# A change to a kernel

A Trainium2 kernel in raw Bass. Each change is traced through the code before it is run; then its result is given, and at the end why.

## The inputs

From the reference program:

~~~python
D_MODEL = 1024
BATCH = 1
SEQ = 256
DEPTH = 1
DEC_BATCH = 8
DEC_SEQ = 1
PAST_LEN = 256
PAGE_SIZE = 128
HEAD_DIM = 64
NSA_HEADS = 8
NSA_KV_HEADS = 2
NSA_GROUP = NSA_HEADS // NSA_KV_HEADS
CMP_BLOCK = 32
CMP_STRIDE = 16
CMP_HIDDEN = 256
SEL_BLOCK = 64
N_SEL = 8
WINDOW = 512
NSA_Q_BLOCK = 64
MOBA_HEADS = 8
MOBA_BLOCK = 256
MOBA_TOPK = 3
MOBA_Q_BLOCK = 32
N_EXPERTS = 32
TOP_K = 4
D_FF = D_MODEL
SWIGLU_LIMIT = 7.0
SWIGLU_ALPHA = 1.702
MOE_BLOCK = 128
ROPE_THETA = 10000.0
EPS = 1e-6
NEG = -1e30
POS_BIG = 1e30
kernel_name = 'nsa_moba_gated_hybrid_moe_step'
~~~

The reference program's inputs, by name, type and shape:

~~~text
x_prompt: float32 [1, 256, 1024]
x_sample: float32 [8, 1, 1024]
cache_nsa_cmp_k: float32 [20, 128, 2, 64]
cache_nsa_cmp_v: float32 [20, 128, 2, 64]
cache_nsa_sel_k: float32 [20, 128, 2, 64]
cache_nsa_sel_v: float32 [20, 128, 2, 64]
cache_nsa_win_k: float32 [8, 256, 2, 64]
cache_nsa_win_v: float32 [8, 256, 2, 64]
cache_moba_k: float32 [20, 128, 8, 64]
cache_moba_v: float32 [20, 128, 8, 64]
page_table: int32 [8, 2]
norm_attn: float32 [1024]
w_in: float32 [1024, 4888]
g_qa: float32 [64]
g_ka: float32 [3, 64]
g_kc: float32 [64]
cmp_pos_k: float32 [32, 64]
cmp_w1_k: float32 [2048, 256]
cmp_w2_k: float32 [256, 64]
cmp_pos_v: float32 [32, 64]
cmp_w1_v: float32 [2048, 256]
cmp_w2_v: float32 [256, 64]
g_qb: float32 [64]
g_kb: float32 [64]
w_up_a: float32 [512, 1024]
w_up_b: float32 [512, 1024]
w_out: float32 [1024, 1024]
norm_ffn: float32 [1024]
w_router: float32 [1024, 32]
b_router: float32 [32]
w_gu: float32 [32, 1024, 2048]
b_gu: float32 [32, 2048]
w_down: float32 [32, 1024, 1024]
b_down: float32 [32, 1024]
~~~

## The kernel

This version passes the check below. Parts that the changes do not touch are left out, as marked.

~~~python
from contextlib import ExitStack
import numpy as np
import concourse.bass as bass
from concourse import mybir
F32 = mybir.dt.float32
I32 = mybir.dt.int32
BF16 = mybir.dt.bfloat16
U32 = mybir.dt.uint32
ALU = mybir.AluOpType
ACT = mybir.ActivationFunctionType
X = mybir.AxisListType.X
P = 128
D = 1024
KC = D // P
SEQ = 256
DB = 8
TOK = SEQ + DB
NT = 3
# ... lines 19 to 23 left out
NSA_H, NSA_G, GRP = 8, 2, 4
MOBA_H = 8
KVA = NSA_G * HD
NC = 15
CST_R = 16
HID = 256
NEXP, TOPK = 32, 4
CAP = 64
# ... lines 32 to 34 left out
PASSES = NEXP + 1
# ... lines 36 to 41 left out
BLOCK_AT = [512, 1024, 0, 1304, 1816, 2328]
BLOCK_W = [512, 280, 512, 512, 512, 512]
GATES_AT = 2840
def constants():
# ... lines 46 to 50 left out
    half = HD // 2
# ... lines 52 to 76 left out
    passes = np.arange(PASSES)
# ... lines 78 to 92 left out
    at, cols = {}, 0
    for name, a in parts.items():
        n = int(np.prod(a.shape[1:]))
        at[name] = (cols, a.shape[1:])
        cols += n
    packed = np.concatenate([np.asarray(a, np.float32).reshape(P, -1) for a in parts.values()], 1)
    return at, np.ascontiguousarray(packed, dtype=np.float32)
def build(nc, t, const_at, const_w):
    ctx = ExitStack()
    with ctx:
        total = 53200
        arena = ctx.enter_context(nc.sbuf_tensor("arena", [P, total], F32))
        banks = ctx.enter_context(nc.psum_tensor("banks", [P, 8, 512], F32))
# ... lines 106 to 113 left out
        def at(offset, *dims):
            n = int(np.prod(dims))
            assert offset + n <= total, (offset, n)
            v = arena[:, offset:offset + n]
            if len(dims) == 1:
                return v
            names = "abcd"[:len(dims)]
            return v.rearrange(f"p ({' '.join(names)}) -> p {' '.join(names)}",
                               **{k: d for k, d in zip(names[1:], dims[1:])})
# ... lines 123 to 161 left out
        items = [proj_item(a, w) for a, w in zip(BLOCK_AT, BLOCK_W)]
# ... lines 163 to 166 left out
        KEYS, GATES, VALUES, UP_A, OUT_B, UP_B, OUT_A = len(items), len(items) + 4, len(items) + 8, len(items) + 12, len(items) + 13, len(items) + 14, len(items) + 15
# ... lines 168 to 176 left out
        def load_item(eng, n):
# ... lines 178 to 182 left out
            elif isinstance(item, tuple):
                _, names, pair = item
# ... lines 185 to 222 left out
        x_in, gain_in, n_root, n_scaled, n_turned = [sem(f"n_x{i}") for i in range(NT)], sem("n_gain"), sem("n_root"), sem("n_scaled"), sem("n_turned")
        n_sq, n_kept, n_clear = sem("n_sq"), [sem(f"n_kept{i}") for i in range(NT)], sem("n_clear")
# ... lines 225 to 236 left out
        K_CMP, K_WIN, Q_A, Q_B, K_B, V_B = range(6)
# ... lines 238 to 314 left out
        early, early_in = [at(out_at, 2 * D), at(d_at, 2 * D)], sem("early_in")
# ... lines 316 to 344 left out
        bias_parts = at(m_at + 3 * D, 3 * D // 2).bitcast(BF16)
        SPLIT = 3 * NEXP
# ... lines 347 to 360 left out
        def dense_loads(sp):
# ... lines 362 to 379 left out
            for q in range(3):
                rows = slice(NEXP * q, NEXP * q + NEXP)
                sp.dma_start(bias[rows, 0:2 * D], t["b_gu"]).then_inc(bias_in, 16)
                sp.dma_start(bias[rows, 2 * D:3 * D], t["b_down"]).then_inc(bias_in, 16)
# ... lines 384 to 406 left out
        def compress_pool(pool):
# ... lines 408 to 427 left out
            for step, less in enumerate(("less_first", "less_second", None)):
                nc.gpsimd.tensor_copy(bias_parts[0:SPLIT, :], bias[0:SPLIT, :]).then_inc(bias_split, 1)
# ... lines 430 to 433 left out
            nc.gpsimd.memset(acc, 0.0).then_inc(S["added"], 1)
        def copy_rows(eng, copy, e):
            eng.wait_ge(rope_done, 5)
            for job in range(e, 20, 2):
                eng.wait_ge(c_turned, job + 1)
                if job < 2:
                    eng.wait_ge(n_clear, CLEARED + 2)
                    pairs = rT[job][:, 18, :].rearrange("p (r c) -> p c r", c=CST_R)
                    copy(pairs[:, 0:2, :], banks[:, job % 4, 0:CST_R].rearrange("p (c r) -> p c r", r=8)).then_inc(c_out[e], 1)
                else:
                    i, q = cmp_jobs[job - 2]
                    pairs = rT[i][:, 2 * q:2 * q + 2, :].rearrange("p a (r c) -> p a c r", c=CST_R)
                    copy(pairs, banks[:, job % 4, 0:2 * P].rearrange("p (a c r) -> p a c r", a=NSA_G, r=8)).then_inc(c_out[e], 1)
        def copy_keys(eng, copy, jobs):
            for b in jobs:
# ... lines 449 to 451 left out
                copy(kT[b % 4], banks[:, b % 4, :]).then_inc(k_out[b % 2], 1)
        def compress_pe(pe):
# ... lines 454 to 470 left out
            for i in range(2):
# ... lines 472 to 475 left out
                for m in range(2):
                    for r in range(CST_R):
                        first = CST_R * (r % 8) + r // 8
# ... lines 479 to 483 left out
        def turn_keys(pe, b):
            n = KEYS + b // 2
            rows = cached_rows(n, b % 2)
# ... lines 487 to 529 left out
        def attend_pe(pe):
# ... lines 531 to 541 left out
                mm = nc.tensor.matmul(banks[:, 6, P * j:P * j + P], const("spread")[0:NC, j, :], vc_rows[0:NC, 0, :], start=True, stop=True)
# ... lines 543 to 596 left out
            def unit_values(u):
# ... lines 598 to 606 left out
                if kind == "moba":
                    for i, _, n, _ in blocks_of(units[u]):
                        for k in range(n // P):
                            for x in range(2):
                                mm = nc.tensor.matmul(bank[x][:, P * i:P * i + P], v_moba[:, k, P * j + 64 * x:P * j + 64 * x + 64],
                                                      probT[u % 2][x][:, P * tile:P * tile + P], start=(k == 0), stop=(k == n // P - 1),
                                                      tile_position=(0, 64 * x))
# ... lines 614 to 653 left out
            for half in range(2):
# ... lines 655 to 658 left out
                rows = [cached_rows(VALUES + b // 2, b % 2) for b in range(DB)]
# ... lines 660 to 711 left out
        def keep(eng, copy, x, u):
# ... lines 713 to 716 left out
            copy(probT[u % 2][x][:, 0:n], banks[:, B_T + x, 0:n]).then_inc(a_kept[x], 1)
        def attend_act(act):
# ... lines 719 to 723 left out
            nc.scalar.copy(kcT, banks[:, 7, 0:NC + 120]).then_inc(c_kept, 1)
            copy_keys(act, nc.scalar.copy, (6,))
            for i, (dst, src, rows) in enumerate(((p_nsa, banks[:, S_NSA, 0:257], P), (p_moba, banks[:, S_MOBA, 0:257], P), (p_cmp[0:64, :], p_cmp[0:64, :], 64))):
                act.wait_ge(d_min, i + 1)
                nc.scalar.activation(dst, src, ACT.Exp, scale=-1.0, bias=soft[0:rows, i:i + 1], accum_out=soft[0:rows, 4 + i:5 + i]).then_inc(d_exp, 1)
# ... lines 729 to 731 left out
            def gate(f):
                act.wait_ge(g_done, f + 1)
                nc.scalar.activation(sig[:, f, :], banks[:, B_GATE, 0:TOK], ACT.Tanh, scale=0.5).then_inc(g_sig, 1)
            for u in range(UNITS + 1):
# ... lines 736 to 745 left out
                else:
                    keep(act, nc.scalar.copy, 0, u - 1)
                    act.wait_ge(d_turned, 2)
                    for k in range(2):
                        src = banks[:, 1, P * k:P * k + P].rearrange("p (j q) -> p j q", q=32)[:, :, 0:16].rearrange("p j (b h) -> p j b h", h=2)
                        dst = pT_moba[:, k, 0:64].rearrange("p (b j h) -> p j b h", b=8, j=4)
                        nc.scalar.copy(dst, src).then_inc(d_kept, 1)
                    src = banks[0:8, 1, 256:384].rearrange("p (j q) -> p j q", q=32)[:, :, 0:16].rearrange("p j (b h) -> p j b h", h=2)
                    nc.scalar.copy(pT_mnew[0:8, 0:64].rearrange("p (b j h) -> p j b h", b=8, j=4), src).then_inc(d_kept, 1)
                    act.wait_ge(d_turned, 3)
                    nc.scalar.copy(pT_cmp[0:120, 0:64], banks[0:120, 2, 0:64]).then_inc(d_kept, 1)
# ... lines 757 to 759 left out
            for n in range(2):
                act.wait_ge(pv_done, n + 1)
                nc.scalar.copy(o_moba[:, n, :], banks[:, 4 + n, :]).then_inc(o_out, 1)
            gate(14)
            act.wait_ge(o_turned, 1)
            for j in range(4):
                for x in range(2):
                    half = slice(64 * x, 64 * x + 64)
                    src = banks[half, 1:3, P * j + 2 * j + x:P * j + 2 * j + x + 97:32]
                    last = nc.scalar.copy(obT[half, j, SEQ:TOK].rearrange("p (n b) -> p n b", n=2), src)
            last.then_inc(o_kept, 1)
            gate(15)
        def compress_dve(dve):
            copy_rows(dve, nc.vector.tensor_copy, 1)
            def spread_queries():
                dve.wait_ge(q_spread, 3)
                dve.wait_ge(p_copied, 11)
                for g in range(2):
# ... lines 778 to 781 left out
                    last = nc.vector.tensor_copy(q_own[half, :, 0:16].rearrange("p j (b x) -> p j b x", x=2)[:, :, :, g], qbT[half, :, SEQ:TOK])
                last.then_inc(q_spread, 1)
# ... lines 784 to 819 left out
        def attend_dve(dve):
            copy_keys(dve, nc.vector.tensor_copy, (1,))
            dve.wait_ge(n_clear, CLEARED + 3)
            for i, dst in enumerate((kc_rows, vc_rows)):
                dve.wait_ge(packed_done, i + 1)
                for part, rows, _ in pieces:
                    nc.vector.tensor_scalar(dst[0:rows, part, :], banks[0:rows, 6 + i, P * part:P * part + P], 0.5, None, ALU.mult).then_inc(rows_out, 1)
# ... lines 827 to 862 left out
            def compressed_rest():
                s = cmp_s.rearrange("p a b (j c) -> p (a b) j c", c=NC)
                dve.wait_ge(cmp_exp, 3)
                for i in range(2):
                    v = cmp_s[:, :, i, :].rearrange("p g (j c) -> p g j c", c=NC)
                    last = nc.vector.tensor_tensor(v, v, const("cmp_in")[:, i, :].unsqueeze(1).unsqueeze(1).broadcast_to([P, 2, 4, NC]), ALU.mult)
# ... lines 869 to 874 left out
                for g in range(2):
                    last = nc.vector.tensor_tensor(cmp_sum[:, 2 * g:2 * g + 2, :], cmp_sum[:, 2 * g:2 * g + 2, :], gates[:, 0:2, g, :, 0], ALU.mult)
                settle(last)
                for g in range(2):
                    for i in range(2):
                        last = nc.vector.tensor_tensor(cmp_p[:, g, i, :].rearrange("p (j c) -> p j c", c=32)[:, :, 0:NC], cmp_s[:, g, i, :].rearrange("p (j c) -> p j c", c=NC),
                                                       cmp_sum[:, 2 * g + i, :].unsqueeze(2).broadcast_to([P, 4, NC]), ALU.mult)
                last.then_inc(cmp_ready, 1)
# ... lines 883 to 940 left out
            for g in range(2):
                half = slice(64 * g, 64 * g + 64)
                src = banks[half, 0, 0:256].rearrange("p (b x) -> p b x", x=32)[:, :, 4 * g:4 * g + 4]
                nc.vector.tensor_copy(oaT[half, :, SEQ:TOK].rearrange("p j b -> p b j"), src).then_inc(o_kept, 1)
        def merge_dve(dve):
            dve.wait_ge(g_sig, 16)
            for m in range(KC):
                for x in range(2):
                    dve.wait_ge(up_done, 2 * m + x + 1)
                    s = sig[:, 8 * x + m, :]
                    nc.vector.scalar_tensor_tensor(s, s, 1.0, banks[:, 4 + 2 * (m % 2) + x, 0:TOK], ALU.add, ALU.mult).then_inc(up_scaled, 1)
# ... lines 952 to 969 left out
        old_up, old_prob, old_sig, old_merged, old_xT = Region(out_at, k_at), Region(k_at + 4 * D, d_at), Region(d_at + KC * TOK + 3 * D, total), Region(d_at, d_at + KC * TOK), Region(moe_at, blk_at)
        wr_at = old_keys.next
        w_router, b_router, gainT, gainX = old_keys.take(KC, NEXP), old_keys.take(NEXP), old_keys.take(KC), old_keys.take(KC)
        tail_rows, unused_sq = at(m_at + 3 * D + 3 * D // 2, D), at(blk_at + 3 * D, D)
        logits, top8, top_f, exps = old_prob.take(NT, NEXP), old_prob.take(NT, 8), old_prob.take(NT, 8), old_prob.take(NT, NEXP)
        top_i = old_prob.take(NT, 8).bitcast(U32)
        hits = old_prob.take(TOPK, NEXP)
        chosen, weight, rank = old_prob.take(NT, NEXP), old_prob.take(NT, NEXP), old_prob.take(NT, NEXP)
        over, den = old_prob.take(4), old_prob.take(4)
        sel_rows = old_sig.take(NT, CAP)
        sel, sel_tail, pick = old_sig.take(2, CAP), old_sig.take_bf16(P, CAP), old_sig.take_bf16(P, P)
        swap, swap_e, order = old_sig.take(PASSES), old_sig.take(NEXP), old_prob.take(PASSES)
        acc = old_up.take(KC, TOK)
        TAIL = 64 + DB
        tail_parts = old_bias.take_bf16(P, D)
        many, triple = at(moe_at, NT, P), at(moe_at + 512, 2, NT, 3 * NEXP)
        twin_at = old_bias.next
        by_expert = old_bias.take(2, TOK)
        by_expert_parts = old_bias.take_bf16(P, 2 * TOK)
        lst, over_hot, over_i, over_base, over_slot = old_bias.take(8), old_bias.take(16), old_bias.take(36).bitcast(I32), old_bias.take(16), old_bias.take(16)
        order_i, moved, unused = old_bias.take(36).bitcast(I32), old_bias.take(4), old_bias.take(NEXP)
        rank_of, expert_at, slot_of = old_bias.take(NT, PASSES), old_bias.take(PASSES), old_bias.take(17)
        selT, past = old_bias.take(TOK), old_bias.take(4)
# ... lines 993 to 998 stand in the diff
        y = old_merged.take(D)
        names = ("sel", "pick", "gathered", "xkept", "xturned", "xtkept", "used", "gu", "clip", "sigm", "prod", "aturned",
                 "atkept", "half_down", "ydone", "ykept", "spread", "stkept", "scat", "added")
        S = {n: sem("e_" + n) for n in names}
        r_in, r_folded, h_done, h_turned, h_kept = (sem("r_" + x) for x in ("in", "folded", "hdone", "hturned", "hkept"))
        r_sq, r_mean, r_root, r_inv, r_scaled = (sem("r_" + x) for x in ("sq", "mean", "root", "inv", "scaled"))
        r_logits, r_chosen, r_ranked, r_shifted, r_exp, r_counted = (sem("r_" + x) for x in ("logits", "chosen", "ranked", "shifted", "exp", "counted"))
        r_tail_cast, r_tail_left = sem("r_tail_cast"), sem("r_tail_left")
        h_ss, h_mean, h_root, h_inv = small[:, 32:36], small[:, 36:37], small[:, 40:43], small[:, 44:47]
        BG, BU, BX, BT, BA, BY, BS = 0, 1, 2, 3, 4, 5, 6
        l_tripled, l_turned, l_wanted, l_found, l_listed, l_read = (sem("l_" + x) for x in ("tripled", "turned", "wanted", "found", "listed", "read"))
        f_turned, f_added, o_past = sem("f_turned"), sem("f_added"), sem("o_past")
        t_scat, t_added = sem("t_scat"), sem("t_added")
# ... lines 1012 to 1015 left out
        def unless_first(eng, s, value):
            if not (isinstance(value, int) and value <= 0):
                eng.wait_ge(s, value)
        def piece_at(to, nth):
            if isinstance(nth, int) and nth == 0:
# ... lines 1021 to 1024 left out
        def gather(pe, q):
# ... lines 1026 to 1028 left out
            for i in range(2):
                for x in range(2):
                    nc.tensor.matmul(banks[64 * x:64 * x + 64, BX, :], sel[:, i, :], h[:, i, 512 * x:512 * x + 512],
                                     start=(i == 0), stop=False, tile_position=(0, 64 * x))
            for x in range(2):
                mm = nc.tensor.matmul(banks[64 * x:64 * x + 64, BX, :], sel_tail[0:TAIL, :], tail_parts[0:TAIL, 512 * x:512 * x + 512],
                                      start=False, stop=True, tile_position=(0, 64 * x))
            mm.then_inc(S["gathered"], 1)
        def gather_first(pe, i, picked):
            pe.wait_ge(rows_picked, picked)
            r = ROWS[i]
            for x in range(2):
                mm = nc.tensor.matmul(banks[64 * x:64 * x + 64, BX, :], sel_rows[0:r, i, :], h[0:r, i, 512 * x:512 * x + 512],
                                      start=(i == 0), stop=(i == 1), tile_position=(0, 64 * x))
            if i == 1:
                mm.then_inc(S["gathered"], 1)
        def turn_rows(pe, q):
            pe.wait_ge(S["xkept"], q + 1)
            for k in range(4):
                first = 2 * P * (k // 2) + k % 2
                mm = nc.tensor.transpose(banks[:, BT, P * k:P * k + P], xg[:, first:first + 2 * P - 1:2], ident)
            mm.then_inc(S["xturned"], 1)
# ... lines 1051 to 1057 stand in the diff
                if c == 0:
                    pe.wait_ge(S["added"], 4 * pair + 1)
                if c == 3:
# ... lines 1061 to 1067 stand in the diff
            unless_first(pe, S["clip"], 3 * q)
            for b in range(2):
                for x in range(2):
                    nc.tensor.matmul(banks[64 * x:64 * x + 64, BG + b, :], pick[0:SPLIT, 64 * half:64 * half + CAP], bias_parts[0:SPLIT, D * b + 512 * x:D * b + 512 * x + 512],
                                     start=True, stop=False, tile_position=(0, 64 * x))
        def gate_up(pe, q, place, half, scattered=None, between=None, biased=False):
            if not biased:
                gate_bias(pe, q, half)
            pe.wait_ge(S["xtkept"], q + 1)
            for c in range(KC):
                part = c // 2
                second = isinstance(q, int) and q == 1
                s, value = (expert_slot(part), 32 + dense_count[expert_slot(part)]) if second else piece_at(part, place)
                ahead = second and part == 3
                if c % 2 == 0 and ahead:
                    pe.wait_ge(early_in, 32)
                elif c % 2 == 0:
                    pe.wait_ge(ring_in[s], value)
                w = early[c % 2] if ahead else ring[:, s, :].rearrange("p (c n) -> p c n", c=2)[:, c % 2, :]
                for b in range(2):
                    for x in range(2):
                        mm = nc.tensor.matmul(banks[64 * x:64 * x + 64, BG + b, :], xgT[:, c % 4, 64 * (c // 4):64 * (c // 4) + 64],
                                              w[:, D * b + 512 * x:D * b + 512 * x + 512], start=False, stop=(c == KC - 1), tile_position=(0, 64 * x))
                if c % 2:
                    mm.then_inc(S["used"] if c < KC - 1 else S["gu"], 1)
                if scattered is not None and c == 1:
                    pe.wait_ge(S["atkept"], q)
                    scatter(pe, scattered, q - 1)
                if between is not None:
                    between(c)
        def gate_up_twice(pe, q, place):
            for k in (0, 1):
                pe.wait_ge(S["xtkept"], q + k + 1)
            pe.wait_ge(S["pick"], q + 1)
# ... lines 1102 to 1106 left out
            for g in range(4):
                nc.tensor.matmul(banks[AGAIN * g:AGAIN * g + AGAIN, BX, :], pick[0:SPLIT, 0:AGAIN], bias_parts[0:SPLIT, 512 * g:512 * g + 512],
                                 start=True, stop=False, tile_position=(0, AGAIN * g))
            for part in range(4):
                s, value = piece_at(part, place)
                pe.wait_ge(ring_in[s], value)
                done = S["used"] if part < 3 else S["gu"]
                w = ring[:, s, :].rearrange("p (c n) -> p c n", c=2)
                for c in (2 * part, 2 * part + 1):
                    for b in range(2):
                        for x in range(2):
                            mm = nc.tensor.matmul(banks[64 * x:64 * x + 64, BG + b, :], xgT[:, c % 4, 64 * (c // 4):64 * (c // 4) + 64],
                                                  w[:, c % 2, D * b + 512 * x:D * b + 512 * x + 512], start=False, stop=(c == KC - 1), tile_position=(0, 64 * x))
                mm.then_inc(done, 1)
                for c in (2 * part, 2 * part + 1):
                    for g in range(4):
                        mm = nc.tensor.matmul(banks[AGAIN * g:AGAIN * g + AGAIN, BX, :], xgT_twin[:, c % 4, 64 * (c // 4):64 * (c // 4) + AGAIN],
                                              w[:, c % 2, 512 * g:512 * g + 512], start=False, stop=(c == KC - 1), tile_position=(0, AGAIN * g))
                mm.then_inc(done, 1)
        def spread(pe, pair, passes, picks=pick):
            pe.wait_ge(S["pick"], passes)
            pe.wait_ge(S["atkept"], passes - 1)
# ... lines 1129 to 1167 stand in the diff
                mm = nc.tensor.transpose(banks[:, BA, 2 * AGAIN * k:2 * AGAIN * k + 2 * AGAIN], act_in[0:2 * AGAIN, k:k + 4 * P - 3:4], ident[0:2 * AGAIN, 0:2 * AGAIN])
            mm.then_inc(S["aturned"], 1)
        def down_again(pe, q, parity, nth):
            pe.wait_ge(S["ykept"], 2 * q)
            pe.wait_ge(S["atkept"], q + 1)
            for g in range(4):
                nc.tensor.matmul(banks[AGAIN * g:AGAIN * g + AGAIN, BY, 0:256], pick_twin[0:SPLIT, 0:AGAIN], bias_parts[0:SPLIT, 2 * D + 256 * g:2 * D + 256 * g + 256],
                                 start=True, stop=False, tile_position=(0, AGAIN * g))
            for part in range(2):
                piece, landed_in, value = down_piece(part, parity, nth)
                pe.wait_ge(landed_in, value)
                for c in range(4):
                    w = piece(c)
                    for g in range(4):
                        mm = nc.tensor.matmul(banks[AGAIN * g:AGAIN * g + AGAIN, BY, 0:256], aT_twin[:, c, AGAIN * part:AGAIN * part + AGAIN],
                                              w[:, 256 * g:256 * g + 256], start=False, stop=(part == 1 and c == 3), tile_position=(0, AGAIN * g))
                mm.then_inc(S["ydone" if part else "half_down"], 1)
# ... lines 1185 to 1196 left out
        def keep_rows(act, q):
            act.wait_ge(S["gathered"], q + 1)
            nc.scalar.copy(xg, banks[:, BX, :]).then_inc(S["xkept"], 1)
        def gain_rowsT(dve, q, rows=xgT):
            dve.wait_ge(S["xturned"], q + 1)
            gains = gainX.rearrange("p (x k) -> p k x", x=2).unsqueeze(3).broadcast_to([P, 4, 2, CAP])
            nc.vector.tensor_tensor(rows.rearrange("p k (x s) -> p k x s", x=2), banks[:, BT, :].rearrange("p (k x s) -> p k x s", k=4, x=2),
# ... lines 1204 to 1207 left out
        def keep_productT(act, q, product=aT):
            act.wait_ge(S["aturned"], q + 1)
            nc.scalar.copy(product.rearrange("p a b -> p (a b)"), banks[:, BA, :]).then_inc(S["atkept"], 1)
        def sigmoid_again(act, q):
            act.wait_ge(S["clip"], 3 * q + 1)
            nc.scalar.activation(sgm[0:2 * AGAIN, :], gate[0:2 * AGAIN, :], ACT.Sigmoid, scale=ALPHA).then_inc(S["sigm"], 1)
        def keep_productT_again(act, q):
            act.wait_ge(S["aturned"], q + 1)
            nc.scalar.copy(aT_twin, banks[:, BA, 0:4 * 2 * AGAIN].rearrange("p (c r) -> p c r", c=4)).then_inc(S["atkept"], 1)
        def keep_out_again(act, q):
            act.wait_ge(S["ydone"], q + 1)
            for g in range(4):
# ... lines 1220 to 1233 stand in the diff
            nc.vector.tensor_scalar(sel_tail[0:TAIL, :], const("iota")[0:TAIL, 0:CAP], position(2)[0:TAIL], None, ALU.is_equal).then_inc(S["sel"], 1)
        def picked(one_hot, half):
            nc.vector.tensor_copy(pick[0:SPLIT, 64 * half:64 * half + 64], one_hot.broadcast_to([SPLIT, 64])).then_inc(S["pick"], 1)
        def clip_product(dve, q, first=BG):
            dve.wait_ge(S["gu"], q + 1)
            nc.vector.tensor_scalar(gate, banks[:, first, :], LIMIT, None, ALU.min).then_inc(S["clip"], 1)
            nc.vector.tensor_scalar(up, banks[:, first + 1, :], LIMIT, -LIMIT, ALU.min, ALU.max).then_inc(S["clip"], 1)
# ... lines 1241 to 1255 left out
        def product(dve, q):
# ... lines 1257 to 1260 left out
        def select_by_slot(dve, pair, slot_number, items=None):
            dve.wait_ge(S["spread"], pair + 1)
            if items is None:
                unless_first(dve, S["scat"], 4 * pair)
            else:
                dve.wait_ge(t_scat, 5 * items)
            nc.vector.tensor_scalar(selT, banks[:, BT, 0:TOK], slot_number, None, ALU.is_equal).then_inc(S["stkept"], 1)
            dve.wait_ge(S["stkept"], 2 * pair + 1)
            nc.vector.tensor_tensor(selT, banks[:, BA, 0:TOK], selT, ALU.mult).then_inc(S["stkept"], 1)
        def add(dve, pair):
            for c in range(4):
                dve.wait_ge(S["scat"], 4 * pair + c + 1)
                v = acc[:, c:c + 5:4, :]
                nc.vector.tensor_tensor(v, scatter_banks(c)[:, :, 0:TOK], v, ALU.add).then_inc(S["added"], 1)
        def sum_rows(i, n):
            return slice(32 * n, 32 * n + DB) if i == 2 else slice(0, P)
        def add_tokens(dve, scattered):
            for (i, n, bank), done in zip(LAST_SUMS, (1, 2, 3, 4, 4, 5)):
                dve.wait_ge(t_scat, scattered + done)
                rows = sum_rows(i, n)
                v = sums_to[i][rows, 512 * n:512 * n + 512]
                nc.vector.tensor_tensor(v, banks[rows, bank, :], v, ALU.add).then_inc(t_added, 1)
# ... lines 1283 to 1295 left out
        LAST = PASSES - 1
        PAIRS = PASSES // 2
# ... lines 1298 to 1362 left out
        def route_act(act):
            def keep_turned(i, chunks, bank, turn):
                r = ROWS[i]
                act.wait_ge(h_turned, turn)
                nc.scalar.copy(hT[:, chunks[0]:chunks[-1] + 1, P * i:P * i + r], banks[:, bank, 0:r * len(chunks)].rearrange("p (c n) -> p c n", n=r)).then_inc(h_kept, 1)
# ... lines 1368 to 1372 left out
            def root(i, k, bias):
                r = ROWS[i]
                nc.scalar.activation(h_root[0:r, i:i + 1], h_ss[0:r, k:k + 1], ACT.Sqrt, scale=1.0 / D, bias=bias[0:r, :]).then_inc(r_root, 1)
# ... lines 1376 to 1384 left out
            for q in (1, 2):
                act.wait_ge(r_scaled, 1)
                nc.scalar.copy(tail_rows[32 * q:32 * q + DB, :], tail_rows[0:DB, :]).then_inc(n_sq, 1)
# ... lines 1388 to 1393 left out
            nc.scalar.copy(tail_parts[0:TAIL, :], tail_rows[0:TAIL, :]).then_inc(r_tail_cast, 1)
# ... lines 1395 to 1398 left out
        def route_dve(dve):
            def split_bias(step):
                dve.wait_ge(bias_split, step + 1)
                nc.vector.scalar_tensor_tensor(bias[0:SPLIT, :], bias_parts[0:SPLIT, :], const(("less_first", "less_second")[step])[0:SPLIT, 0:1],
                                               bias[0:SPLIT, :], ALU.mult, ALU.add).then_inc(bias_left, 1)
# ... lines 1404 to 1428 left out
            for j in range(4):
                last = nc.vector.tensor_copy(quarters[0:DB, 256 * j:256 * j + 256], banks[32 * j:32 * j + DB, 4, 0:256])
# ... lines 1431 to 1440 left out
            nc.vector.tensor_scalar(h_mean, h_ss[:, 2:3], 1.0 / D, EPS, ALU.mult, ALU.add).then_inc(r_mean, 1)
# ... lines 1442 to 1447 left out
            def pick_rows(i):
                r = ROWS[i]
                nc.vector.tensor_scalar(sel_rows[0:r, i, :], const("iota")[0:r, 0:CAP], rank[0:r, i, 0:1], h_inv[0:r, i:i + 1], ALU.is_equal, ALU.mult).then_inc(rows_picked, 1)
# ... lines 1451 to 1461 left out
        def experts_sp(sp):
# ... lines 1463 to 1496 left out
            last = sp.value_load(order_i[0:1, LAST:LAST + 1], min_val=0, max_val=NEXP - 1)
# ... lines 1498 to 1503 left out
            with sp.If(n > 0):
                with sp.Fori(0, n_items) as k:
                    with sp.If(n > k):
                        e = listed_expert(sp, k)
                        sp.wait_ge(S["ydone"], k + PASSES)
# ... lines 1509 to 1515 left out
        def experts_pe(pe):
            def step(q, place, before, half, spread_pair=None, scattered=None):
                gate_up(pe, q, place, half, scattered)
                if scattered is not None:
                    pe.wait_ge(S["added"], 4 * scattered + 5)
# ... lines 1521 to 1524 left out
                if spread_pair is not None:
                    pe.wait_ge(S["stkept"], 2 * spread_pair + 2)
# ... lines 1527 to 1531 left out
                    nc.tensor.matmul(banks[:, 7, 0:1], const("before"), over[:, 1:2], start=True, stop=True).then_inc(l_found, 1)
                if c == 3:
                    pe.wait_ge(l_wanted, 2)
                    nc.tensor.matmul(banks[:, 7, 1:2], const("before"), over[:, 3:4], start=True, stop=True)
# ... lines 1536 to 1562 left out
            pe.wait_ge(S["stkept"], 2)
# ... lines 1564 to 1574 left out
            down(pe, TWICE - 1, 1, TWICE // 2 - 1, 1)
            turn_product(pe, TWICE)
# ... lines 1577 to 1579 left out
            pe.wait_ge(S["atkept"], TWICE + 1)
            turn_product_again(pe, TWICE + 1)
            def pair_before(c):
                if c == 1:
                    pe.wait_ge(S["atkept"], TWICE + 2)
                    scatter(pe, TWICE // 2 - 1, TWICE)
            gate_up(pe, TWICE + 2, TWICE + 1, 0, None, pair_before)
            pe.wait_ge(S["added"], 2 * TWICE + 1)
            spread(pe, TWICE // 2, TWICE + 2, pick_twin)
            gather(pe, TWICE + 3)
            down(pe, TWICE, 0, TWICE // 2, 0, pick_twin)
            down_again(pe, TWICE + 1, 0, TWICE // 2)
            pe.wait_ge(S["stkept"], TWICE + 2)
            turn_rows(pe, TWICE + 3)
            turn_product(pe, TWICE + 2)
            with pe.Fori(TWICE // 2 + 1, PAIRS - 1) as k:
                step(2 * k + 1, 2 * k, (1, k - 1), 1, k, k - 1)
# ... lines 1597 to 1606 stand in the diff
                        pe.wait_ge(f_added, half + 1)
# ... lines 1608 to 1622 stand in the diff
                with pe.Fori(0, n_items) as k:
                    with pe.If(n > k):
                        m = k + PASSES
                        pe.wait_ge(t_added, 6 * k + 6)
                        gather(pe, m)
                        turn_rows(pe, m)
                        gate_up(pe, m, k + NEXP, 0)
                        turn_product(pe, m)
                        pe.wait_ge(S["atkept"], m + 1)
                        spread(pe, k + PAIRS + 1, m + 1)
                        down(pe, m, 1, k + NEXP // 2, 0)
                        scatter_tokens(pe, k + PAIRS + 1, m + 1)
                        pe.wait_ge(t_added, 6 * k + 12)
        def experts_act(act):
            def step(q, half, scattered):
                sigmoid(act, q)
                keep_rows(act, q + 1)
                keep_productT(act, q)
                keep_out(act, q - 1, 1 - half, scattered)
# ... lines 1642 to 1644 left out
            for q in (1, 2):
                act.wait_ge(r_tail_left, q)
                nc.scalar.copy(tail_parts[0:TAIL, :], tail_rows[0:TAIL, :]).then_inc(r_tail_cast, 1)
            sigmoid(act, 0)
            keep_rows(act, 1)
            keep_productT(act, 0)
# ... lines 1651 to 1658 left out
            keep_out(act, TWICE - 1, 1, None)
            keep_productT(act, TWICE)
            sigmoid_again(act, TWICE + 1)
            keep_rows(act, TWICE + 2)
            keep_productT_again(act, TWICE + 1)
            sigmoid(act, TWICE + 2)
            keep_rows(act, TWICE + 3)
            keep_out(act, TWICE, 0, TWICE // 2)
            keep_out_again(act, TWICE + 1)
            keep_productT(act, TWICE + 2)
            with act.Fori(TWICE // 2 + 1, PAIRS - 1) as k:
                step(2 * k + 1, 1, k)
# ... lines 1671 to 1679 stand in the diff
                with act.Fori(0, n_items) as k:
                    with act.If(n > k):
                        m = k + PASSES
# ... lines 1683 to 1689 stand in the diff
            def lists():
                dve.wait_ge(l_found, 2)
                settle(nc.vector.tensor_copy(lst[:, 0:4], banks[:, 7, 1:5]))
                nc.vector.tensor_scalar(over_hot, const("iota")[:, 0:16], lst[:, 0:1], over[:, 3:4], ALU.is_equal, ALU.mult).then_inc(l_wanted, 1)
                settle(nc.vector.scalar_tensor_tensor(lst[:, 4:5], lst[:, 2:3], float(TWICE), lst[:, 1:2], ALU.mult, ALU.subtract))
                settle(nc.vector.tensor_scalar(lst[:, 5:6], lst[:, 4:5], -1.0, float(TWICE), ALU.mult, ALU.add))
                nc.vector.tensor_scalar(lst[:, 6:7], lst[:, 2:3], -4096.0, 4096.0 + CAP, ALU.mult, ALU.add)
                nc.vector.scalar_tensor_tensor(swap_e, const("iota")[:, 0:NEXP], lst[:, 5:6], const("twice_place"), ALU.is_equal, ALU.subtract)
                settle(nc.vector.scalar_tensor_tensor(swap, const("place_of"), lst[:, 5:6], const("twice"), ALU.is_equal, ALU.subtract))
                settle(nc.vector.scalar_tensor_tensor(order, swap, lst[:, 4:5], const("place_of"), ALU.mult, ALU.add))
                nc.vector.tensor_copy(order_i[0:1, 0:PASSES], order[0:1, :]).then_inc(l_listed, 1)
                nc.vector.tensor_scalar(expert_at, order, const("over_expert")[:, 0:1], None, ALU.is_equal)
                nc.vector.scalar_tensor_tensor(slot_of, const("slot_twice"), lst[:, 6:7], const("slots"), ALU.mult, ALU.add)
                nc.vector.tensor_copy(rank_of[:, :, 0:TWICE + 1], rank[:, :, 0:TWICE + 1])
                nc.vector.tensor_copy(rank_of[:, :, TWICE + 1:PASSES], rank[:, :, TWICE:NEXP])
                for i in range(NT):
                    settle(nc.vector.tensor_tensor_reduce(unused, rank[:, i, :], swap_e, -1.0, 0.0, ALU.mult, ALU.add, moved[:, i:i + 1]))
                for i in range(NT):
                    last = nc.vector.scalar_tensor_tensor(rank_of[:, i, :], swap, moved[:, i:i + 1], rank_of[:, i, :], ALU.mult, ALU.add)
                settle(last)
# ... lines 1710 to 1724 left out
            for i in range(NT):
                last = nc.vector.tensor_copy(many[:, i, :].rearrange("p (k e) -> p k e", k=4), chosen[:, i, :].unsqueeze(1).broadcast_to([P, 4, NEXP]))
            last.then_inc(r_counted, 1)
            for q in (1, 2):
                last = nc.vector.tensor_copy(rank[32 * q:32 * q + DB, 2, :], rank[0:DB, 2, :])
            settle(last)
            nc.vector.tensor_tensor(exps, logits, top8[:, :, 0:1].broadcast_to([P, NT, NEXP]), ALU.subtract).then_inc(r_shifted, 1)
# ... lines 1732 to 1752 left out
            for x, table in enumerate((rank, weight)):
                for i in range(NT):
                    last = nc.vector.tensor_copy(triple[:, x, i, :].rearrange("p (k e) -> p k e", k=3), table[:, i, :].unsqueeze(1).broadcast_to([P, 3, NEXP]))
            last.then_inc(l_tripled, 1)
# ... lines 1757 to 1763 left out
            for x in range(2):
                last = nc.vector.tensor_copy(by_expert[0:SPLIT, x, :], banks[0:SPLIT, 5 + x, 0:TOK])
# ... lines 1766 to 1789 left out
            nc.vector.tensor_copy(pick_twin[0:SPLIT, :], expert(TWICE).broadcast_to([SPLIT, P])).then_inc(S["pick"], 1)
# ... lines 1791 to 1794 left out
            product(dve, TWICE)
# ... lines 1796 to 1804 left out
            clip_product(dve, TWICE + 2)
            select_by_slot(dve, TWICE // 2, slot_of[:, TWICE // 2:TWICE // 2 + 1])
            product(dve, TWICE + 2)
            dve.wait_ge(S["half_down"], TWICE + 1)
            picked(expert(TWICE + 3), 1)
            gain_rowsT(dve, TWICE + 3)
            with dve.Fori(TWICE // 2 + 1, PAIRS - 1) as k:
# ... lines 1812 to 1817 stand in the diff
                    dve.wait_ge(f_turned, 6 if i == 2 else 2 * i + half + 1)
# ... lines 1819 to 1828 stand in the diff
                    with dve.If(n > k):
                        m = k + PASSES
                        e = listed_expert(dve, k)
                        for i in range(NT):
                            last = nc.vector.tensor_scalar(past[:, i:i + 1], rank[:, i, bass.ds(e, 1)], over_base[:, bass.ds(k, 1)], None, ALU.subtract)
                        last.then_inc(o_past, 1)
                        dve.wait_ge(o_past, k + 1)
                        select(lambda i: past[:, i:i + 1])
                        picked(const("expert_of")[0:SPLIT, bass.ds(e, 1)], 0)
# ... lines 1838 to 1847 stand in the diff
                for kv, name in enumerate(("cache_nsa_cmp_k", "cache_nsa_cmp_v")):
                    for group in range(NSA_G):
                        eng.dma_start(cmp_rows[kv][64 * g:64 * g + 64, 1 + b, group].rearrange("p (two d) -> p two d", two=2),
                                      t[name][page].rearrange("(p two) g d -> p g two d", two=2)[:, group]).then_inc(cache_in, 16)
        with nc.Block() as block:
            @block.sync
            def _(sp):
                first, source = items[0](0)
# ... lines 1856 to 1858 left out
                sp.dma_start(first[:, 0:KC // 2, :], source[:, 0:KC // 2, :]).then_inc(half_in, 16)
                sp.dma_start(x[:, 1, :], t["x_prompt"][0, P:2 * P, :]).then_inc(x_in[1], 16)
                sp.dma_start(x[0:DB, 2, :], t["x_sample"].rearrange("a b d -> (a b) d")).then_inc(x_in[2], 16)
                sp.dma_start(first[:, KC // 2:KC, :], source[:, KC // 2:KC, :]).then_inc(ring_in[0], 16)
# ... lines 1863 to 1909 left out
            def _(pe):
# ... lines 1911 to 1926 left out
                def project(n, between=None):
# ... lines 1928 to 1957 left out
                    for c in range(KC):
                        for j in range(4):
# ... lines 1960 to 1962 left out
                            out, part = banks[32 * j:32 * j + 32, 4 + n % 2, 0:q], weights[:, c, P * j:P * j + q]
                            if n == Q_A:
                                out, part = out.rearrange("p (g d) -> p g d", g=NSA_G), columns(c)[:, j]
# ... lines 1966 to 1998 left out
            def _(act):
                act.wait_ge(n_clear, 1)
                nc.scalar.activation(small[:, 12:13], eps, ACT.Sqrt)
                for i in range(NT):
# ... lines 2003 to 2006 left out
                    nc.scalar.activation(rstd[0:r, i:i + 1], sumsq[0:r, i:i + 1], ACT.Sqrt, scale=1.0 / D, bias=eps[0:r, :]).then_inc(n_root, 1)
# ... lines 2008 to 2015 left out
                def evacuate(n, between=None):
# ... lines 2017 to 2023 left out
                    for i in range(2):
                        act.wait_ge(proj_done, 3 * n + i + 1)
                        src = banks[:, 2 * (n % 2) + i, 0:w]
                        if n == V_B:
                            nc.scalar.copy(v_moba[:, i, :], src).then_inc(tile_out, 1)
                            continue
                        nc.scalar.copy(tiles(raw[n % 4], w)[:, i, :], src).then_inc(tile_out, 1)
# ... lines 2031 to 2035 left out
                    if n < V_B:
                        rows = 64 if n == K_WIN else P
                        if n == 0:
                            act.wait_ge(n_clear, 5)
                        nc.scalar.copy(decoded(raw[n % 4])[0:rows, :], bank[0:rows, 0:P]).then_inc(dec_out, 1)
                        nc.scalar.activation(decoded(squares[n % 2])[0:rows, :], bank[0:rows, 0:P], ACT.Square).then_inc(dec_out, 1)
                    if n == K_CMP:
                        nc.scalar.copy(v_sel[0:DB, 2, :], bank[96:96 + DB, 0:P]).then_inc(dec_out, 1)
                    if n == K_WIN:
                        nc.scalar.copy(v_win[0:DB, 2, :], bank[32:32 + DB, 0:P]).then_inc(dec_out, 1)
                        nc.scalar.copy(g_nsa[0:DB, 2, :], bank[64:64 + DB, 0:24]).then_inc(dec_out, 1)
                    if n == V_B:
                        for j in range(4):
                            nc.scalar.copy(v_moba[0:DB, 2, P * j:P * j + P], bank[32 * j:32 * j + DB, 0:P]).then_inc(dec_out, 1)
# ... lines 2050 to 2052 left out
                def copies(n):
                    for k in range(jobs_of[n]):
# ... lines 2055 to 2057 left out
                        if n in (K_CMP, K_WIN):
                            dst, j = (ksT, 2) if n == K_CMP else (kwT, 0)
                            nc.scalar.copy(dst[:, 0:SEQ], bank[:, 0:SEQ])
                            nc.scalar.copy(dst[:, SEQ:TOK], bank[:, 256 + 32 * j:256 + 32 * j + DB]).then_inc(p_copied, 1)
                        elif k < 2:
                            nc.scalar.copy(turned_to[n][:, 2 * k:2 * k + 2, 0:SEQ], bank.rearrange("p (j c) -> p j c", j=2)).then_inc(p_copied, 1)
                        else:
                            nc.scalar.copy(turned_to[n][:, :, SEQ:TOK], bank[:, 0:P].rearrange("p (j b) -> p j b", j=4)[:, :, 0:DB]).then_inc(p_copied, 1)
# ... lines 2066 to 2095 left out
            def _(dve):
# ... lines 2097 to 2127 left out
                for n in range(5):
# ... lines 2129 to 2139 left out
                    if n in segs:
                        for c0, g, rows in segs[n]:
# ... lines 2142 to 2157 left out
                            last = nc.vector.tensor_tensor(b, cb, sb, ALU.add)
                            if c0 != segs[n][-1][0]:
                                settle(last)
                    else:
# ... lines 2162 to 2169 left out
                        last = nc.vector.tensor_tensor(row, xcos, xsin, ALU.add)
                    last.then_inc(rope_done, 1)
# ... lines 2172 to 2201 left out
~~~

## The check

Each version is built for the chip and then run in the instruction-level simulator with its race detector on. The run must end, and the outputs must be finite and agree with the reference within bounds. A version can fail by a data race, a semaphore race, a deadlock, NaN or inf, wrong values, a read of memory that it has not written, or a refusal by the build. The simulator fills memory that was never written with NaN and refuses most reads of bytes that still belong to an earlier tile.

## Change 1, to the kernel above

~~~diff
--- before.py
+++ after.py
@@ -993,6 +993,7 @@
         xg, xgT, gate = old_o.take(512), old_o.take(4, P), old_o.take(512)
         hT = at(moe_at, KC, TOK)
         xgT_twin, aT_twin = at(twin_at, 4, P), at(wr_at, 4, 2 * AGAIN)
+        aT_last = at(twin_at, 4, P)
         sums_to = [at(d_at + D, D), at(m_at + 3 * D + 3 * D // 2, D), at(out_at, D)]
         pick_twin = old_keys.take_bf16(P, P)
         up, sgm, act_in, aT = old_xT.take(512), old_xT.take(512), old_xT.take(512), old_xT.take(4, P)
@@ -1051,7 +1052,7 @@
         def scatter_banks(c):
             first = (BS, BX, BA, BS)[c]
             return banks[:, first:first + 2, :]
-        def scatter(pe, pair, passes):
+        def scatter(pe, pair, passes, rows=P):
             pe.wait_ge(S["ykept"], 2 * passes)
             pe.wait_ge(S["stkept"], 2 * pair + 2)
             for c in range(4):
@@ -1061,7 +1062,7 @@
                     pe.wait_ge(S["added"], 4 * pair + 2)
                 out = scatter_banks(c)
                 for x in range(2):
-                    mm = nc.tensor.matmul(out[:, x, 0:TOK], y[:, 512 * x + P * c:512 * x + P * c + P], selT, start=True, stop=True)
+                    mm = nc.tensor.matmul(out[:, x, 0:TOK], y[0:rows, 512 * x + P * c:512 * x + P * c + P], selT[0:rows, :], start=True, stop=True)
                 mm.then_inc(S["scat"], 1)
         def gate_bias(pe, q, half):
             pe.wait_ge(S["pick"], q + 1)
@@ -1129,39 +1130,42 @@
             for x, b in enumerate((BT, BA)):
                 mm = nc.tensor.matmul(banks[:, b, 0:TOK], picks[0:SPLIT, :], by_expert_parts[0:SPLIT, TOK * x:TOK * x + TOK], start=True, stop=True)
             mm.then_inc(S["spread"], 1)
-        def scatter_tokens(pe, pair, passes, first=True, last=True):
+        def scatter_tokens(pe, pair, passes):
             pe.wait_ge(S["stkept"], 2 * pair + 2)
             for i, n, bank in LAST_SUMS:
                 if i == 0:
                     pe.wait_ge(S["ykept"], 2 * passes - 1 + n)
                 if i < 2:
-                    nc.tensor.matmul(banks[:, bank, :], selT[:, P * i:P * i + P], y[:, 512 * n:512 * n + 512], start=first, stop=last).then_inc(t_scat, 1)
+                    nc.tensor.matmul(banks[:, bank, :], selT[:, P * i:P * i + P], y[:, 512 * n:512 * n + 512], start=True, stop=True).then_inc(t_scat, 1)
                 elif n == 0:
                     for x in range(2):
                         mm = nc.tensor.matmul(banks[32 * x:32 * x + DB, bank, :], selT[:, SEQ:TOK], y[:, 512 * x:512 * x + 512],
-                                              start=first, stop=last, tile_position=(0, 32 * x))
+                                              start=True, stop=True, tile_position=(0, 32 * x))
                     mm.then_inc(t_scat, 1)
         def turn_product(pe, q):
             pe.wait_ge(S["prod"], q + 1)
             for k in range(4):
                 mm = nc.tensor.transpose(banks[:, BA, P * k:P * k + P], act_in[:, k:k + 4 * P - 3:4], ident)
             mm.then_inc(S["aturned"], 1)
-        def down(pe, q, parity, nth, half, picks=pick, product=aT):
-            unless_first(pe, S["ykept"], 2 * q)
+        def down(pe, q, parity, nth, half, picks=pick, product=aT, bank=BY, between=None):
+            if bank == BY:
+                unless_first(pe, S["ykept"], 2 * q)
             pe.wait_ge(S["atkept"], q + 1)
             for part in range(2):
                 if part == 0:
                     for x in range(2):
-                        nc.tensor.matmul(banks[64 * x:64 * x + 64, BY, :], picks[0:SPLIT, 64 * half:64 * half + CAP], bias_parts[0:SPLIT, 2 * D + 512 * x:2 * D + 512 * x + 512],
+                        nc.tensor.matmul(banks[64 * x:64 * x + 64, bank, :], picks[0:SPLIT, 64 * half:64 * half + CAP], bias_parts[0:SPLIT, 2 * D + 512 * x:2 * D + 512 * x + 512],
                                          start=True, stop=False, tile_position=(0, 64 * x))
                 piece, landed_in, value = down_piece(part, parity, nth)
                 pe.wait_ge(landed_in, value)
                 for c in range(4):
                     w = piece(c)
                     for x in range(2):
-                        mm = nc.tensor.matmul(banks[64 * x:64 * x + 64, BY, :], product[:, c, 64 * part:64 * part + 64],
+                        mm = nc.tensor.matmul(banks[64 * x:64 * x + 64, bank, :], product[:, c, 64 * part:64 * part + 64],
                                               w[:, 512 * x:512 * x + 512], start=False, stop=(part == 1 and c == 3), tile_position=(0, 64 * x))
                 mm.then_inc(S["ydone" if part else "half_down"], 1)
+                if between is not None and part == 0:
+                    between()
         def turn_product_again(pe, q):
             pe.wait_ge(S["prod"], q + 1)
             for k in range(4):
@@ -1220,14 +1224,14 @@
                 kept = nc.scalar.copy(y[CAP:CAP + AGAIN, 256 * g:256 * g + 256], banks[AGAIN * g:AGAIN * g + AGAIN, BY, 0:256])
                 if g % 2:
                     kept.then_inc(S["ykept"], 1)
-        def keep_out(act, q, half, scattered, items=None):
+        def keep_out(act, q, half, scattered, items=None, bank=BY):
             act.wait_ge(S["ydone"], q + 1)
             if scattered is not None:
                 unless_first(act, S["scat"], 4 * scattered)
             if items is not None:
                 act.wait_ge(t_scat, 5 * items)
             for x in range(2):
-                nc.scalar.copy(y[64 * half:64 * half + 64, 512 * x:512 * x + 512], banks[64 * x:64 * x + 64, BY, :]).then_inc(S["ykept"], 1)
+                nc.scalar.copy(y[64 * half:64 * half + 64, 512 * x:512 * x + 512], banks[64 * x:64 * x + 64, bank, :]).then_inc(S["ykept"], 1)
         def select(position):
             for i in range(2):
                 nc.vector.tensor_scalar(sel[:, i, :], const("iota")[:, 0:CAP], position(i), h_inv[:, i:i + 1], ALU.is_equal, ALU.mult)
@@ -1597,10 +1601,14 @@
                 step(2 * k + 2, 2 * k + 1, (0, k), 0)
             k = PAIRS - 1
             step(2 * k + 1, 2 * k, (1, k - 1), 1, k, k - 1)
-            def turn_sums(c):
-                i = c // 2
-                if c % 2 == 0 or i >= NT:
+            def sums_before(c):
+                if c == 1:
+                    pe.wait_ge(S["atkept"], LAST)
+                    scatter(pe, PAIRS - 1, LAST - 1, CAP)
+                    pe.wait_ge(S["added"], 4 * PAIRS + 1)
+                if c % 2 == 0 or c == 1:
                     return
+                i = c // 2 - 1
                 r = ROWS[i]
                 for half in range(2):
                     if i == 2:
@@ -1608,15 +1616,15 @@
                     for k in range(4):
                         mm = nc.tensor.transpose(banks[0:r, (BS, BX, BS)[i] + half, P * k:P * k + P], acc[:, 4 * half + k, P * i:P * i + r], ident)
                     mm.then_inc(f_turned, 1)
-            gate_up(pe, LAST, NEXP - 1, 0, None, turn_sums)
-            down(pe, LAST - 1, 0, NEXP // 2 - 1, 1)
-            turn_product(pe, LAST)
+            def turn_last():
+                pe.wait_ge(S["stkept"], 2 * PAIRS + 2)
+                turn_product(pe, LAST)
+            gate_up(pe, LAST, NEXP - 1, 0, None, sums_before)
+            spread(pe, PAIRS, PASSES)
+            down(pe, LAST - 1, 0, NEXP // 2 - 1, 1, between=turn_last)
+            down(pe, LAST, 1, NEXP // 2 - 1, 0, product=aT_last, bank=BT)
             pe.wait_ge(f_added, 6)
-            scatter_tokens(pe, PAIRS - 1, LAST, last=False)
-            pe.wait_ge(S["atkept"], PASSES)
-            spread(pe, PAIRS, PASSES)
-            down(pe, LAST, 1, NEXP // 2 - 1, 0)
-            scatter_tokens(pe, PAIRS, PASSES, first=False)
+            scatter_tokens(pe, PAIRS, PASSES)
             pe.wait_ge(l_listed, 3)
             n = listed(pe)
             with pe.If(n > 0):
@@ -1671,9 +1679,9 @@
                 step(2 * k + 2, 0, None)
             step(LAST - 1, 1, PAIRS - 1)
             sigmoid(act, LAST)
+            keep_productT(act, LAST, aT_last)
             keep_out(act, LAST - 1, 1, None)
-            keep_productT(act, LAST)
-            keep_out(act, LAST, 0, None, 1)
+            keep_out(act, LAST, 0, PAIRS, bank=BT)
             act.wait_ge(l_listed, 3)
             n = listed(act)
             with act.If(n > 0):
@@ -1683,7 +1691,7 @@
                         keep_rows(act, m)
                         sigmoid(act, m)
                         keep_productT(act, m)
-                        keep_out(act, m, 0, None, k + 2)
+                        keep_out(act, m, 0, None, k + 1)
         def experts_dve(dve):
             ranks = lambda q: (lambda i: rank_of[:, i, bass.ds(q, 1)])
             expert = lambda q: expert_at[0:SPLIT, bass.ds(q, 1)]
@@ -1812,6 +1820,7 @@
                 step(2 * k + 1, 1, k, k - 1)
                 step(2 * k + 2, 0)
             step(LAST - 1, 1, PAIRS - 1, PAIRS - 2)
+            add(dve, PAIRS - 1)
             for i in range(NT):
                 r = ROWS[i]
                 for half in range(2):
@@ -1819,10 +1828,10 @@
                     cols = slice(512 * half, 512 * half + 512)
                     nc.vector.tensor_tensor(sums_to[i][sum_rows(i, half), cols], banks[0:r, (BS, BX, BS)[i] + half, :], h[0:r, i, cols], ALU.add).then_inc(f_added, 1)
             clip_product(dve, LAST)
+            select_by_slot(dve, PAIRS, slot_of[:, PAIRS - 1:PAIRS])
             product(dve, LAST)
-            select_by_slot(dve, PAIRS, slot_of[:, PAIRS:PAIRS + 1], 1)
             dve.wait_ge(f_added, 6)
-            add_tokens(dve, 5)
+            add_tokens(dve, 0)
             n = listed(dve)
             with dve.If(n > 0):
                 with dve.Fori(0, n_items) as k:
@@ -1838,10 +1847,10 @@
                         gain_rowsT(dve, m)
                         clip_product(dve, m)
                         product(dve, m)
-                        select_by_slot(dve, k + PAIRS + 1, over_slot[:, bass.ds(k, 1)], k + 2)
+                        select_by_slot(dve, k + PAIRS + 1, over_slot[:, bass.ds(k, 1)], k + 1)
                         dve.wait_ge(stored["y"], y_store_count)
                         dve.wait_ge(t_added, 6 * k + 6)
-                        add_tokens(dve, 5 * k + 10)
+                        add_tokens(dve, 5 * k + 5)
         def cached(eng, b):
             for g in range(N_PAGES):
                 page = eng.value_load(pages[0:1, 2 * b + g:2 * b + g + 1], min_val=0, max_val=t["cache_nsa_cmp_k"].shape[0] - 1)
~~~

### Trace

1. Hunks in order.
 - `aT_last = at(twin_at, 4, P)`: a new SBUF view, 512 words.
 - `scatter` gains `rows`, which slices `y` and `selT` by partition.
 - `scatter_tokens` loses `first`/`last`, so each of its matmuls is now a whole group.
 - `down` gains `bank` and `between`, and skips its `ykept` wait unless the bank is BY.
 - `keep_out` gains `bank`.
 - PE tail: `turn_sums` becomes `sums_before`, with a pair-15 scatter at c=1 and transposes at c=3, 5, 7. `spread(pe, PAIRS, PASSES)` now directly follows `gate_up`, and `f_added, 6` is waited on after both `down` calls.
 - ACT tail: `keep_productT` goes to `aT_last` and moves before `keep_out(31)`; pass 32 is read from BT; item counts are lowered by one.
 - DVE tail: adds `add(dve, PAIRS - 1)`; the select moves before `product` and uses column PAIRS-1; the `add_tokens` bases drop by 5.

2. Constants: PASSES=33, LAST=32, PAIRS=16. Banks: BG=0, BU=1, BX=2, BT=3, BA=4, BY=5, BS=6 (6 and 7 in pairs).

3. Is the pair-15 scatter at c=1 ready? `atkept` 32 covers passes 0 to 31, so BA has been read. `scatter(pe, 15, 31, 64)` waits for `ykept` 62 (passes 0 to 30) and `stkept` 32. ACT's `step(31, 1, 15)` runs `keep_out(30, 0, 15)`, which brings `ykept` to 62. Rows 0..63 of `y` are pass 30, half 0. Inside, c=0 waits for `added` 61 and c=3 for 62. Banks 2 and 3 are free because `gate_up` waited for `xtkept` 33, which follows the reads of BX and BT. This closes.

4. Does `added` reach 65? The memset gives 1, pairs 0 to 14 give 60, and the new `add(dve, 15)` gives 4, so the total is 65 = 4*16+1. DVE calls it right after `step(31, ..., 14)` and needs only `scat` 61..64, which PE issues at c=1. There is no cycle, and `acc` is complete before the transposes.

5. Run the transposes by hand with `i = c // 2 - 1`.
 - c=3, i=0: banks 6 and 7, `f_turned` 1, 2.
 - c=5, i=1: banks `BX + half` = 2 and 3, `f_turned` 3, 4.
 - c=7, i=2: `pe.wait_ge(f_added, half + 1)`, so 1 then 2, banks 6 and 7, `f_turned` 5, 6.
 Banks 6 and 7 are reused only after the two i=0 adds. The even c values and c=1 return early, so no i is out of range.

6. What orders the next PE writes after DVE's reads? DVE runs `tensor_tensor(sums_to[i]..., banks[0:r, (BS, BX, BS)[i] + half, :], ...)` in the order i=0 (`f_added` 1, 2), i=1 (3, 4), i=2 (5, 6). The read of bank 3 is i=1, half=1, and its completion is `f_added` 4.

7. After c=7, PE runs `spread(pe, PAIRS, PASSES)`. Its waits are `S["pick"]` 33, already met in `gate_bias`, and `S["atkept"]` 32, already met at c=1. Then it issues `nc.tensor.matmul(banks[:, b, 0:TOK], ...)` for b = BT, then BA. BT is bank 3, columns 0..263, all partitions. The greatest `f_added` value PE has waited for is 2.

8. Can another wait imply `f_added` 4? Between the bank 3 transposes and the spread PE has only the `ring_in` wait for the last weight piece, the matmuls of c=6 and c=7, and the c=7 transposes with their two `f_added` waits. The weight DMA is paced by PE's own `used` and `gu` and does not depend on DVE's sums. `f_added` 2 means i=0 is done; the two i=1 adds come after it on DVE and may still be running. So no printed line orders DVE's read of bank 3 before PE's write to it. The removed order had `pe.wait_ge(f_added, 6)` ahead of `spread`.

9. What does that cost? The write covers columns 0..263 of the same bank and quadrants that DVE reads over 512 columns, so even the bytes overlap. The Trainium skill's PSUM page says the hardware neither arbitrates nor stalls when TensorE writes a bank and quadrant that VectorE reads, and that the reader gets wrong data. The second spread bank, BA, is safe: the c=2 scatter result in banks 4 and 5 was read before `added` 65.

10. Remaining PE writes. `turn_last` waits for `stkept` 34, after DVE has read both spread banks, and then overwrites BA. `down(LAST, bank=BT)` waits for `atkept` 33, which follows `turn_last`, so its BT write comes after the select. Pass 31 uses BY under `ykept` 62. These close.

11. `aT_last` spans 512 words from `twin_at`; `by_expert` takes 2*264 = 528 there, so `by_expert_parts`, which `spread` reads, begins beyond it. ACT writes `aT_last` while `down(31)` still reads `aT`, and the buffers differ.

12. `keep_out(31, 1, None)` writes rows 64..127, while the pair-15 scatter reads rows 0..63 only. `keep_out(32, 0, 16)` waits for `scat` 64. `select_by_slot(16)` also waits for `scat` 64 before rewriting `selT`, and `spread` 17 before reading. These close.

13. Half 0 is now pass 32 and half 1 pass 31, so both halves need ordinary slots, as in column 15. The table for `slots` is left out. The item counts agree: `t_scat` is 5 after the tail, matching `5 * (k + 1)` at k=0 and `add_tokens(dve, 0)`. The banks in `LAST_SUMS` are left out.

14. No deadlock appears: DVE's select needs `scat` 64 and the spread, both of which PE issues before `turn_last`; ACT then keeps `aT_last` and pass 31 in an order PE can feed. The fault that stands is step 8: PE's spread into bank 3 is unordered with DVE's i=1, half=1 read. The race detector should report it whatever the timing, ahead of any value comparison. The forecast is a data race on PSUM.

Verdict before the run: it fails with a data race (chance of passing: 7 in 100).

### Result

The version failed with a data race.

~~~text
PsumBankConflict: PSUM bank conflict (core 0): PE WRITE(banks) and the earlier DVE READ(banks) both use PSUM bank 3, partitions 0-31, and nothing orders them: the earlier instruction is DVE instruction #904 and engine PE is only synchronized with DVE instructions through #902.
Prior Instruction I-6839 : DVE TensorTensor wait:S[f_turned]>=4 out=[dt.float32@arena_set+38876:[[53200, 128], [1, 512]]] in=[dt.float32@banks_set+1536:[[4096, 128], [1, 512]], dt.float32@arena_set+30684:[[53200, 128], [1, 512]]] op=AluOpType.add  update:S[f_added]++1
Current Instruction I-4477 :  PE Matmult wait:S[e_atkept]>=32 out=[dt.float32@banks_set+1536:[[4096, 128], [1, 264]]] in=[dt.bfloat16@arena_set+69592:[[106400, 96], [1, 264]], dt.bfloat16@arena_set+105078:[[106400, 96], [1, 128]]] start_tensor_calc=True stop_tensor_calc=True tile_size=(128, 128) tile_position=(0, 0) 
~~~

## Trying a fix

Step 8 found it: DVE #904 is the `f_added` 4 add reading bank 3, and PE's synchronization through #902 matches `f_added` 2. The Matmult into bank 3, 264 columns wide with `e_atkept` 32, is the moved spread's BT write, which needs a wait for 4.

~~~diff
--- before.py
+++ after.py
@@ -1621,4 +1621,5 @@
                 turn_product(pe, LAST)
             gate_up(pe, LAST, NEXP - 1, 0, None, sums_before)
+            pe.wait_ge(f_added, 4)
             spread(pe, PAIRS, PASSES)
             down(pe, LAST - 1, 0, NEXP // 2 - 1, 1, between=turn_last)
~~~

Count 4 covers both i=1 adds, so the spread follows DVE's last read of bank 3. Those adds need only `f_turned` 3 and 4, issued at c=5, so no cycle arises. Increments 5 and 6 follow the counted ones on DVE. BA was freed by `added` 65, and the later wait for 6 still guards the token sums. The left-out slot table, `LAST_SUMS` and `product` could hide a second fault, but their printed uses agree. Chance of passing: 88 in 100.

The patched version passed the check.

The run confirms that, with the wait for 4 in place, the check finds no race, deadlock or wrong value; the patched version was not run on a chip. The patch cures the fault: it orders the spread after the i=1 adds and no later ones. It gives up the overlap of the spread with those adds, and it leaves the moved spread, the extra scatter and the direct use of BT as the change made them.

## Why change 1 failed

The rule comes from the Trainium skill's PSUM page: two engines may not use one bank and quadrant unless something orders them. Before the change, `pe.wait_ge(f_added, 6)` stood before `spread` and ordered it after all six adds.

A chip could be harmed if the two accesses overlap in time (not run): the skill page says colliding readers mostly get wrong data and the hardware does not stall.

The trace in hindsight. The forecast of a data race was right, and by the right cause. Steps 5 to 8 decided it, and they hold. Step 8 rested on left-out weight-load lines for its claim that the DMA is "paced by PE's own `used`"; the message settles that nothing else ordered PE after the bank 3 read. Step 13 left the `slots` table and the `LAST_SUMS` banks open; the patched version's pass settles them for the check only. The trace named no second fault, and the run of the patched version showed none.

To carry over. When a change moves an engine's PSUM access ahead of an existing semaphore wait, list each bank and quadrant the access touches. Check that the waits still ahead of it, on whatever semaphores, order it after every earlier read or write there by another engine.
